# A change to a kernel

A Trainium2 kernel in raw Bass. Each change is traced through the code before it is run; then its result is given, and at the end why.

## The inputs

From the reference program:

~~~python
D_MODEL = 2048
BATCH = 1
SEQ = 256
DEPTH = 1
DEC_BATCH = 8
DEC_SEQ = 4
PAST_LEN = 1024
PAGE_SIZE = 128
GLA_HEADS = 4
GLA_DK = D_MODEL // 16
GLA_DV = D_MODEL // 8
GLA_GATE_RANK = 16
GLA_TAU = 16.0
GLA_CHUNK = 32
FOX_HEADS = 8
FOX_DH = D_MODEL // 16
Q_BLOCK = 128
N_GROUPS = 4
EXPERTS_PER_GROUP = 4
N_EXPERTS = N_GROUPS * EXPERTS_PER_GROUP
TOP_K_IN_GROUP = 2
D_EXPERT = D_MODEL // 4
RMS_EPS = 1e-6
GLA_KW = GLA_HEADS * GLA_DK
GLA_VW = GLA_HEADS * GLA_DV
FOX_W = FOX_HEADS * FOX_DH
IN_SPLIT = (GLA_KW, GLA_KW, GLA_VW, GLA_VW, GLA_GATE_RANK, FOX_W, FOX_W, FOX_W, FOX_HEADS, D_MODEL, D_MODEL)
D_IN = sum(IN_SPLIT)
kernel_name = 'hybrid_gla_fox_hmoe_step'
~~~

The reference program's inputs, by name, type and shape:

~~~text
x_prompt: float32 [1, 256, 2048]
x_sample: float32 [8, 4, 2048]
cache_k: float32 [1, 80, 128, 8, 128]
cache_v: float32 [1, 80, 128, 8, 128]
cache_logf: float32 [1, 80, 128, 8]
state_gla: float32 [1, 8, 4, 128, 256]
page_table: int32 [8, 8]
c_prompt: float32 [1, 2048]
c_sample: float32 [8, 2048]
w_ada: float32 [1, 2048, 12288]
b_ada: float32 [1, 12288]
g_norm1: float32 [1, 2048]
g_norm2: float32 [1, 2048]
g_final: float32 [2048]
w_in: float32 [1, 2048, 10264]
w_a2: float32 [1, 16, 512]
b_a: float32 [1, 512]
b_f: float32 [1, 8]
g_gla_norm: float32 [1, 256]
w_up_a: float32 [1, 1024, 2048]
w_up_b: float32 [1, 1024, 2048]
w_out: float32 [1, 2048, 2048]
w_grp: float32 [1, 2048, 4]
b_grp: float32 [1, 4]
w_exp: float32 [1, 2048, 16]
b_exp: float32 [1, 16]
w_gate_e: float32 [1, 16, 2048, 512]
w_up_e: float32 [1, 16, 2048, 512]
w_down_e: float32 [1, 16, 512, 2048]
~~~

## The kernel

This version passes the check below. Parts that the changes do not touch are left out, as marked.

~~~python
from contextlib import ExitStack
import concourse.bass as bass
from concourse import mybir
ALU = mybir.AluOpType
ACT = mybir.ActivationFunctionType
AX = mybir.AxisListType
F32 = mybir.dt.float32
I32 = mybir.dt.int32
P = 128
D = 2048
KT = D // P
TP = 256
DB, DT = 8, 4
TS = DB * DT
T = TP + TS
NC = 1 + DB
H_A, DV = 4, 256
VB = DV // P
H_B = 8
PAST, PAGE = 1024, 128
NPG = PAST // PAGE
# ... lines 22 to 24 left out
TT = 96
# ... lines 26 to 30 left out
SCALE = float(P) ** -0.5
BIG = 1e30
N_SMALL = 10
# ... lines 34 to 38 left out
COL_GA = COL_FB + 8
COL_GB = COL_GA + D
# ... lines 41 to 54 stand in the diff
        "table_ready list_ready").split(),
}
def ds(i, n):
    return bass.ds(i, n)
def build(nc, io, out):
    with ExitStack() as ctx:
        made = {}
        def sem(name):
            if name not in made:
                made[name] = ctx.enter_context(nc.semaphore(name))
            return made[name]
        reached = {name: 0 for name in STEPS}
        def step(name):
            for engine, names in STEPS.items():
                if name in names:
                    return sem(engine), names.index(name) + 1
        def reach(name):
            s, n = step(name)
            engine = [e for e, names in STEPS.items() if name in names][0]
            assert n == reached[engine] + 1, name
            reached[engine] = n
            return s
        def sb(name, shape, dt=F32):
# ... lines 78 to 82 left out
        work2 = sb("work2", [P, 2976])
        ident = sb("ident", [P, P])
        ones = sb("ones", [P, P])
        fox_mask = sb("fox_mask", [P, P])
        new_mask = sb("new_mask", [P, TS])
        own_seq = sb("own_seq", [P, DB])
# ... lines 89 to 93 left out
        ms = sb("ms", [P, T])
        brow = sb("brow", [1, 20])
        bfc = sb("bfc", [H_B, 1])
        ptab = sb("ptab", [1, DB * NPG], I32)
        fT = sb("fT", [H_B, T])
        shifted = sb("shifted", [P, TS])
        wtab = sb("wtab", [1, 2 + NWIN], I32)
# ... lines 101 to 106 stand in the diff
            return ring[:, (s % SLOTS) * SLOT:(s % SLOTS + 1) * SLOT]
        def ztile(i, n=1):
            return z[:, i * T:(i + n) * T].rearrange("p (n t) -> p n t", t=T)
        qa, ka, va, ra = ztile(0, 4), ztile(4, 4), ztile(8, 8), ztile(16, 8)
        qb, kb, vb = ztile(24, 8), ztile(32, 8), ztile(40, 8)
        oaT, obT, mgT = ztile(0, 8), qb, ztile(8, 16)
# ... lines 113 to 151 left out
        w3 = z[:, 8 * T:24 * T]
        kbTok = w3[:, 0:2048].rearrange("p (c n) -> p c n", c=2)
        prob = w3[:, 2048:2048 + 768].rearrange("p (c n) -> p c n", c=2)
        probT = w3[:, 2816:2816 + 768].rearrange("p (c n) -> p c n", c=2)
        lfTok = w3[:, 3600:3600 + 24].rearrange("p (c n) -> p c n", c=3)
        st_p = w3[:, 3640:3640 + 16]
        kbS = work2[0:TS, 0:1024]
# ... lines 159 to 175 stand in the diff
        x2tok = z[:, 3 * D:6 * D].rearrange("p (c n) -> p c n", c=3)
        iota_pos = z[:, 13312:13312 + T]
        before = z[0:TT, 13600:13600 + TT]
        blank = z[0:W, 13696:13696 + 4 * NWIN].rearrange("p (w n) -> p w n", n=4)
        rt = work2[0:TT, 1024:2300]
        rrow = work2[0:1, 2300:2300 + NE * NWIN].rearrange("p (w e) -> p w e", e=NE)
        wrt = work2[:, 2480:2480 + KT * 20].rearrange("p (k n) -> p k n", n=20)
        entry = work2[0:TT, 2800:2800 + NT * 8].rearrange("p (c s n) -> p c s n", c=NT, s=2)
        pos_i = work2[0:TT, 2840:2840 + 2 * NT].bitcast(I32)
# ... lines 185 to 220 left out
            return 16 * (place(n) + 1)
        def used(n, turn):
# ... lines 223 to 228 stand in the diff
            sp.dma_start(c_in[0:1, :], io["c_prompt"]).then_inc(sem("c_loaded"), 16)
            sp.dma_start(c_in[1:NC, :], io["c_sample"]).then_inc(sem("c_loaded"), 16)
            def load(dst, src):
                sp.dma_start(dst, src).then_inc(sem("small_loaded"), 16)
            load(bada_rows, io["b_ada"].rearrange("a (r n) -> (a r) n", n=P))
            for n, name in enumerate(("g_norm1", "g_norm2")):
                load(vec_rows[n * 16:(n + 1) * 16, :], io[name].rearrange("a (r n) -> (a r) n", n=P))
            load(vec_rows[32:48, :], io["g_final"].rearrange("(r n) -> r n", n=P))
# ... lines 237 to 242 left out
            sp.dma_start(x_in[:, 0:2, :], io["x_prompt"].rearrange("a (c p) n -> p (a c) n", p=P)).then_inc(sem("x_loaded"), 16)
            sp.dma_start(x_in[0:TS, 2, :], io["x_sample"].rearrange("b t n -> (b t) n")).then_inc(sem("x_loaded"), 16)
# ... lines 245 to 268 left out
            def pages(b, s):
                name = ("cache_k", "cache_v")[s // 2]
                for n in range(4):
                    pg = sp.value_load(ptab[0:1, ds(b * NPG + (s % 2 * 4 + n), 1)], min_val=0, max_val=io["cache_k"].shape[1] - 1)
# ... lines 273 to 325 left out
            for half in range(2):
                sp.dma_start(listed[half * W:(half + 1) * W, :], entries.rearrange("(p w) n -> p (w n)", p=W)).then_inc(sem("listed"), 16)
# ... lines 328 to 346 left out
        def _(pool):
# ... lines 348 to 351 left out
            pool.memset(own_seq[:, :], 1.0)
# ... lines 353 to 356 left out
            pool.affine_select(out=ident[:, :], in_=ident[:, :], compare_op=ALU.not_equal, fill=1.0,
                               base=0, pattern=[[-1, P]], channel_multiplier=1).then_inc(sem("ident_ready"), 1)
            pool.affine_select(out=fox_mask[:, :], in_=fox_mask[:, :], compare_op=ALU.is_ge, fill=-BIG, base=0,
# ... lines 360 to 370 stand in the diff
                                   pattern=[[-DT, DB]], channel_multiplier=1)
                pool.drain()
                pool.affine_select(out=o, in_=o, compare_op=ALU.is_ge, fill=0.0, base=DT - 1,
                                   pattern=[[DT, DB]], channel_multiplier=-1)
                pool.drain()
            pool.iota(ramp[:, :], pattern=[[-1, 4]], base=4, channel_multiplier=0, allow_small_or_imprecise_dtypes=True)
            pool.drain()
            pool.sem_inc(sem("consts_ready"), 1)
            pool.wait_ge(*step("vec_turned"))
            with pool.Fori(0, 2) as i:
# ... lines 381 to 386 stand in the diff
            for n, b in enumerate(LEVELS):
                v = level_mask[:, n, :].rearrange("p (m two t) -> p m two t", two=2, t=b)[:, :, 1, :]
                pool.memset(v, 1.0)
                pool.drain()
                pool.affine_select(out=v, in_=v, compare_op=ALU.is_ge, fill=0.0, base=0,
                                   pattern=[[-2 * b, P // (2 * b)], [0, b]], channel_multiplier=1)
                pool.drain()
                pool.affine_select(out=v, in_=v, compare_op=ALU.is_ge, fill=0.0, base=b - 1,
                                   pattern=[[2 * b, P // (2 * b)], [0, b]], channel_multiplier=-1)
# ... lines 396 to 405 left out
            pool.dma_start(out["v_prompt"][0, 0].rearrange("(c p) h d -> p c (h d)", p=P), vbTok).then_inc(sem("kv_stored"), 16)
            pool.dma_start(out["k_sample"][0].rearrange("b t h d -> (b t) (h d)"), kbS).then_inc(sem("kv_stored"), 16)
# ... lines 408 to 415 stand in the diff
                pool.drain()
                pool.tensor_scalar(oaT[:, n, :], oaT[:, n, :], vcol[:, V_GG + n % 2:V_GG + n % 2 + 1], None, ALU.mult)
            pool.drain()
# ... lines 419 to 431 stand in the diff
                               pattern=[[1, TT]], channel_multiplier=-1)
            for s in range(4):
                pool.iota(entry[:, :, :, s], pattern=[[TT if s == 0 else 2 * TT, NT], [0 if s == 0 else 2 * T, 2]], base=1 if s == 3 else 0,
                          channel_multiplier=1 if s == 0 else 2, allow_small_or_imprecise_dtypes=True)
            pool.memset(blank, 0.0)
            pool.drain()
            for s in (2, 3):
                pool.iota(blank[:, :, s], pattern=[[0, NWIN]], base=4 * T + (s - 2), channel_multiplier=2, allow_small_or_imprecise_dtypes=True)
# ... lines 440 to 473 left out
        def _(pe):
            def mm(o, lhsT, rhs, start, stop, free=False):
                return nc.tensor.matmul(o, lhsT, rhs, start=start, stop=stop, skip_group_check=free)
# ... lines 477 to 480 left out
            def tr(o, i):
                n = i.shape[0]
                return nc.tensor.transpose(o, i, ident[0:n, 0:n])
# ... lines 484 to 500 left out
            pe.wait_ge(sem("small_loaded"), 16 * N_SMALL)
# ... lines 502 to 526 left out
            pe.wait_ge(sem("h1_ready"), 1)
            pe.wait_ge(sem("mod_ready"), 2)
            def win_round(i, late_too):
# ... lines 530 to 560 left out
                if late_too:
                    pe.wait_ge(sem("mod_ready"), i + 2)
                    turn(i + 2, 2, 6)
            with pe.Fori(0, 2) as i:
                win_round(i, True)
# ... lines 566 to 571 stand in the diff
            last.then_inc(reach("lra_fb_ready"), 1)
            pe.wait_ge(*step("lra_copied"))
# ... lines 574 to 578 left out
            last.then_inc(reach("za_ready"), 1)
# ... lines 580 to 595 left out
            pe.wait_ge(sem("mod_ready"), 5)
# ... lines 597 to 599 left out
            pe.wait_ge(*step("za_read"))
            for n in range(8):
                last = tr(ps[0:TS, n // 4, (n % 4) * P:(n % 4 + 1) * P], va[:, n, TP:T])
            last.then_inc(reach("va_turned"), 1)
            pe.wait_ge(*step("va_copied"))
# ... lines 605 to 729 left out
            pe.wait_ge(sem("fox_out"), H_B)
            for g in range(2):
                for c in range(4):
# ... lines 733 to 780 stand in the diff
                score(b, 2)
                score(b, 3)
# ... lines 783 to 811 stand in the diff
                            else:
# ... lines 813 to 819 stand in the diff
                sample_sequence(b, True)
            sample_sequence(DB - 1, False)
            pe.wait_ge(sem("o_all_ready"), DB + 1)
            for g in range(2):
                last = tr(ps[:, 0, g * P:(g + 1) * P], o_all[:, g, :])
# ... lines 825 to 842 left out
            pe.wait_ge(sem("merged"), 17)
# ... lines 844 to 959 left out
        def _(act):
            def f(o, i, func, **kw):
                return nc.scalar.activation(o, i, func, **kw)
            act.wait_ge(sem("w_small_clear"), 1)
            act.dma_start(w_small[:, :, 0:16], io["w_in"][0, :, COL_LRA:COL_LRA + 16].rearrange("(k p) n -> p k n", p=P)).then_inc(sem("w_small_loaded"), 16)
            act.dma_start(w_small[:, :, 32:40], io["w_in"][0, :, COL_FB:COL_FB + 8].rearrange("(k p) n -> p k n", p=P)).then_inc(sem("w_small_loaded"), 16)
# ... lines 966 to 970 left out
            act.wait_ge(*step("ms1_ready"))
            f(ms[:, :], ms[:, :], ACT.Sqrt).then_inc(reach("root1_ready"), 1)
            for j in range(2):
                act.wait_ge(sem("mod_summed"), j + 1)
                f(mod_row[:, j, :], ps[:, j, :], ACT.Copy).then_inc(sem("mod_row_ready"), 1)
            for k in range(KT):
                act.wait_ge(sem("h1_scaled"), k + 1)
                f(hT[:, k, 0:TP], hT[:, k, 0:TP], ACT.Identity, bias=modT[:, k, 0:1]).then_inc(sem("h1_shifted"), 1)
            def win_round(i, late_too):
                for n in range(1, 12, 2):
                    act.wait_ge(sem("win_tile"), i * 12 + (n + 1))
                    f(z[:, ds(i * (12 * T) + n * T, T)], ps[:, n % 6, 0:T], ACT.Copy).then_inc(sem("win_bank_free1"), 1)
                    if n == 11 and late_too:
                        act.wait_ge(sem("mod_summed"), i + 3)
                        act.wait_ge(sem("mod_turned"), i + 2)
                        f(mod_row[:, 2, :], ps[:, 7, :], ACT.Copy).then_inc(sem("mod_row_ready"), 1)
            with act.Fori(0, 2) as i:
                win_round(i, True)
            with act.Fori(2, 4) as i:
                win_round(i, False)
            act.wait_ge(*step("lra_fb_ready"))
            act.dma_start(wa2, io["w_a2"][0]).then_inc(sem("wa2_loaded"), 16)
            act.wait_ge(sem("za_abs"), 1)
            f(buf[0], buf[0], ACT.Exp, scale=-1.0).then_inc(reach("za_exp"), 1)
# ... lines 995 to 1001 stand in the diff
                f(mod_row[:, 2, :], ps[:, 7, :], ACT.Copy).then_inc(sem("mod_row_ready"), 1)
            copy_mod_row(4)
            for n, b in enumerate(LEVELS):
                act.wait_ge(sem("level_rel"), n + 1)
                tt = T if b <= 2 else TP
                for m, half in ((0, 1), (1, 0)):
                    v = level_pair(n)[m][:, :, 0:tt].rearrange("p h (n two t) -> p h n two t", two=2, t=b)[:, :, :, half, :]
                    last = f(v, v, ACT.Exp)
                last.then_inc(sem("level_exp"), 1)
            act.wait_ge(*step("decay_rel"))
            f(buf[2], buf[2], ACT.Exp)
            f(buf[3], buf[3], ACT.Exp)
            f(decay, decay, ACT.Exp).then_inc(reach("decay_exp"), 1)
# ... lines 1015 to 1020 left out
            act.wait_ge(sem("state_updated"), DB)
            f(sig8, ra, ACT.Sigmoid).then_inc(reach("ra_sig"), 1)
            for h in range(H_B):
# ... lines 1024 to 1026 left out
                for q in range(2):
                    lo, n = q * P, P * (q + 1)
                    last = f(prob[:, h % 2, lo:lo + n], ps[:, 1 + h % 2, lo:lo + n], ACT.Exp,
# ... lines 1030 to 1056 stand in the diff
            with act.Fori(0, 4) as g:
                for n in (0, 1, 2, 3, 8, 9, 10, 11):
                    act.wait_ge(sem("up_tile"), g * 16 + (n + 1))
                    m = n if n < 4 else n - 4
                    if n == 0:
                        act.wait_ge(sem("merged"), g * 4 + 1)
                    f(sig_ab[:, m, :], ps[:, n % 8, 0:T], ACT.Sigmoid).then_inc(sem("gate_sig"), 1)
            act.wait_ge(sem("merged"), 17)
            act.dma_start(wrt[:, :, 0:4], io["w_grp"][0].rearrange("(k p) n -> p k n", p=P)).then_inc(sem("router_loaded"), 16)
            act.dma_start(wrt[:, :, 4:20], io["w_exp"][0].rearrange("(k p) n -> p k n", p=P)).then_inc(sem("router_loaded"), 16)
# ... lines 1067 to 1070 left out
            f(ms[:, :], ms[:, :], ACT.Sqrt).then_inc(reach("root2_ready"), 1)
            for k in range(KT):
                act.wait_ge(sem("h2_scaled"), k + 1)
                f(hT[:, k, 0:TP], hT[:, k, 0:TP], ACT.Identity, bias=modT[:, 48 + k, 0:1]).then_inc(sem("h2_shifted"), 1)
            for n in range(12):
                act.wait_ge(sem("htok_turned"), n + 1)
                f(hTok[:, n // 4, (n % 4) * 512:(n % 4 + 1) * 512], ps[0:TT, 2 + n % 4, :], ACT.Copy).then_inc(sem("htok_copied"), 1)
            act.wait_ge(sem("rt_shifted"), 1)
            f(rt[:, 400:412], rt[:, 400:412], ACT.Exp).then_inc(sem("rt_exp"), 1)
            act.wait_ge(sem("rt_shifted"), 2)
            f(rt[:, 420:423], rt[:, 420:423], ACT.Exp).then_inc(sem("rt_exp"), 1)
            for n in range(12):
                t = P if n < 8 else TS
                act.wait_ge(sem("x2_turned"), n + 1)
                f(x2tok[0:t, n // 4, (n % 4) * 512:(n % 4 + 1) * 512], ps[0:t, 2 + n % 4, :], ACT.Copy).then_inc(sem("x2_turned_copied"), 1)
            for n in range(8):
                act.wait_ge(sem("gate_turned"), n + 1)
                o, t = (gate_p, P) if n < 4 else (gate_s, TS)
                f(o[:, (n % 4) * 512:(n % 4 + 1) * 512], ps[0:t, 2 + n % 4, :], ACT.Copy).then_inc(sem("gate_copied"), 1)
# ... lines 1090 to 1097 left out
            with act.Fori(0, windows) as it:
                act.wait_ge(*used(MOE + 2, it))
                act.wait_ge(*used(MOE + 3, it))
                f(sg, ps[0:W, 0, :], ACT.Sigmoid).then_inc(sem("sg_ready"), 1)
                copy_rows(it + 2)
            for c in range(3):
                n = P if c < 2 else TS
                act.wait_ge(sem("x3_ready"), c + 1)
                f(y_b[0:n, c, :], y_a[0:n, c, :], ACT.Square, accum_out=tok_ss[0:n, c:c + 1]).then_inc(sem("x3_squared"), 1)
                act.wait_ge(sem("x3_squared"), c + 1)
                f(tok_rs[0:n, c:c + 1], tok_ss[0:n, c:c + 1], ACT.Sqrt, scale=1.0 / D, bias=eps_col[0:n]).then_inc(sem("x3_root"), 1)
        @block.vector
        def _(v):
            def tt(o, a, b, op):
                return nc.vector.tensor_tensor(o, a, b, op)
            def tsc(o, a, s1, s2, op0, op1=None):
                return nc.vector.tensor_scalar(o, a, s1, s2, op0) if op1 is None else nc.vector.tensor_scalar(o, a, s1, s2, op0, op1)
            def stt(o, a, s, b, op0, op1):
                return nc.vector.scalar_tensor_tensor(out=o, in0=a, scalar=s, in1=b, op0=op0, op1=op1)
            def copy(o, a):
# ... lines 1118 to 1124 stand in the diff
            v.wait_ge(*step("c_sig_ready"))
            tt(c_in[0:NC, :], c_in[0:NC, :], c_sig[0:NC, :], ALU.mult).then_inc(reach("c_silu"), 1)
            nc.vector.memset(cT, 0.0)
            v.drain()
            v.wait_ge(*step("c_turned"))
            copy(cT[:, :, 0:NC], ps[:, 5, 0:KT * NC].rearrange("p (k c) -> p k c", c=NC)).then_inc(reach("cT_ready"), 1)
# ... lines 1131 to 1133 left out
            v.wait_ge(*step("ss1_ready"))
            tsc(ms[:, :], ps[:, 4, 0:T], 1.0 / D, EPS, ALU.mult, ALU.add).then_inc(reach("ms1_ready"), 1)
            v.wait_ge(*step("root1_ready"))
            nc.vector.reciprocal(rstd[:, :], ms[:, :])
            v.wait_ge(*step("vec_turned"))
            copy(vcol[:, 0:150], ps[:, 6, 0:150])
            v.drain()
            def add_bias(section, bank):
# ... lines 1142 to 1146 left out
                bias = vcol[:, at].rearrange("p (c t) -> p t c", c=4).unsqueeze(3).to_broadcast([P, 4, 4, NC])
                tt(o, s, bias, ALU.add).then_inc(sem("mod_ready"), 1)
            for j in range(2):
                add_bias(j, 3 + j)
            v.wait_ge(sem("mod_ready"), 2)
            def modulate(tag, shift, scale, gain):
# ... lines 1153 to 1164 left out
                for k in range(KT):
                    stt(hT[:, k, 0:TP], xT[:, k, 0:TP], mod_a[:, k, 0:1], rstd[:, 0:TP], ALU.mult, ALU.mult).then_inc(sem(f"{tag}_scaled"), 1)
            modulate("h1", 0, KT, V_G1)
            def win_round(i, late_too):
                for n in range(0, 12, 2):
                    v.wait_ge(sem("win_tile"), i * 12 + (n + 1))
                    copy(z[:, ds(i * (12 * T) + n * T, T)], ps[:, n % 6, 0:T]).then_inc(sem("win_bank_free0"), 1)
                if late_too:
                    add_bias(i + 2, 6)
            with v.Fori(0, 2) as i:
# ... lines 1175 to 1180 stand in the diff
            copy(lraT, ps[0:16, 6, 0:T]).then_inc(reach("lra_copied"), 1)
            v.wait_ge(*step("za_ready"))
            for h in range(H_A):
                last = tsc(la[:, h, :], ps[:, h, 0:T], vcol[:, V_BA + h:V_BA + h + 1], None, ALU.add)
            last.then_inc(reach("za_read"), 1)
            v.drain()
            def log_sigmoid(x, e, a, b, c, tag, scale):
                tsc(e, x, -1.0, None, ALU.mult)
# ... lines 1189 to 1215 left out
            v.sem_inc(reach("logf_ready"), 1)
# ... lines 1217 to 1231 left out
            v.sem_inc(reach("va_copied"), 1)
# ... lines 1233 to 1295 left out
            v.sem_inc(reach("decay_rel"), 1)
# ... lines 1297 to 1308 left out
            v.sem_inc(reach("kt_copied"), 1)
# ... lines 1310 to 1389 left out
            for i in range(H_B + 1):
# ... lines 1391 to 1401 left out
                if 1 <= i <= H_B:
# ... lines 1403 to 1407 left out
                    for q in range(2):
                        lo, n = q * P, P * (q + 1)
                        tsc(prob[:, h % 2, lo:lo + n], prob[:, h % 2, lo:lo + n], den[:, q:q + 1], None, ALU.mult)
# ... lines 1411 to 1415 left out
                    copy(probT[:, h % 2, :], ps[:, 3, 0:3 * P]).then_inc(sem("fox_pt"), 1)
                    v.wait_ge(sem("fox_pv"), h + 1)
# ... lines 1418 to 1494 stand in the diff
            v.wait_ge(*step("o_all_turned"))
            copy(obT[:, :, TP:T].rearrange("p (g c) t -> p g c t", g=2), ps[:, 0, 0:2 * P].rearrange("p (g c t) -> p g c t", g=2, c=4))
# ... lines 1497 to 1499 left out
            with v.Fori(0, 4) as g:
                for half in range(2):
                    for t in range(4):
                        v.wait_ge(sem("gate_sig"), g * 8 + (4 * half + t + 1))
                        v.sem_inc(sem("up_bank_free"), 1)
                    for t in range(4):
# ... lines 1506 to 1510 left out
                        if half:
                            tt(mgT[:, ds(g * 4 + t, 1), :].rearrange("p a t -> p (a t)"), sig_ab[:, t, :], sig_ab[:, m, :], ALU.add)\
                                .then_inc(sem("merged"), 1)
# ... lines 1514 to 1526 left out
            tsc(ms[:, :], ps[:, 7, 0:T], 1.0 / D, EPS, ALU.mult, ALU.add).then_inc(reach("ms2_ready"), 1)
# ... lines 1528 to 1687 left out
def kernel(**inputs):
# ... lines 1689 to 1693 left out
    arrays, io, out = {}, {}, {}
    for name in _INS:
        a = _np.ascontiguousarray(inputs[name])
        arrays[f"in_{name}_dram"] = a
        io[name] = nc.dram_tensor(f"in_{name}_dram", a.shape, _mybir.dt.from_np(a.dtype), kind="ExternalInput").ap()
    for name, shape in _OUTS:
# ... lines 1700 to 1703 left out
~~~

## The check

Each version is built for the chip and then run in the instruction-level simulator with its race detector on. The run must end, and the outputs must be finite and agree with the reference within bounds. A version can fail by a data race, a semaphore race, a deadlock, NaN or inf, wrong values, a read of memory that it has not written, or a refusal by the build. The simulator fills memory that was never written with NaN and refuses most reads of bytes that still belong to an earlier tile.

## Change 1, to the kernel above

~~~diff
--- before.py
+++ after.py
@@ -41,14 +41,14 @@
 LEVELS = (64, 32, 16, 8, 4, 2, 1)
 STEPS = {
     "pe_step": (
-        "c_turned ss1_ready vec_turned lra_fb_ready za_ready va_turned kt_turned state1_ready "
+        "c_turned ss1_ready vec_turned past_summed lra_fb_ready za_ready va_turned kt_turned state1_ready "
         "oa_ready update2_ready os_own_ready os_state_ready os_turned ss_a_ready lf_turned "
         "s_new_ready o_all_turned ss2_ready logits_ready rank_ready").split(),
     "act_step": (
         "c_sig_ready root1_ready za_exp zf_exp q_scaled decay_exp oa_squared root_a_ready "
         "ra_sig root2_ready").split(),
     "dve_step": (
-        "c_silu cT_ready ms1_ready lra_copied za_read logf_ready va_copied decay_rel "
+        "c_silu cT_ready ms1_ready forgets_ready past_ready lra_copied za_read logf_ready va_copied decay_rel "
         "decayed_ready kt_copied state1_copied oa_copied gla_prompt_ready update2_used os_summed "
         "gla_sample_ready os_turned_copied gla_scratch_free ms_a_ready rs_a_ready rs_a_inverted "
         "kv_tok_ready f_ready s_new_copied ob_ready work_free ms2_ready member_ready pos_ready "
@@ -101,6 +101,7 @@
         eps_col = vcol[:, 150:151]
         h_rows = nc.dram_tensor("h_rows", [T, D], F32).ap()
         entries = nc.dram_tensor("entries", [W * NWIN, 4], F32).ap()
+        r_rows = nc.dram_tensor("r_rows", [DB * H_B * NPG, PAGE], F32).ap()
         y_rows = nc.dram_tensor("y_rows", [2 * NROW, D // 2], F32).ap()
         ps = ctx.enter_context(nc.psum_tensor("ps", [P, 8, 512], F32))
         def slot(s):
@@ -159,17 +160,18 @@
         vbS = work2[0:TS, 1024:2048]
         ktR = wk[:, 0:8 * 512].rearrange("p (n t) -> p n t", n=8)
         pS = wk[:, 4096:4096 + 2 * 1056].rearrange("p (g n) -> p g n", g=2)
+        r_rep = z[:, 32 * T:32 * T + 2 * PAST].rearrange("p (g n) -> p g n", g=2)
+        pE = z[:, 32 * T + 2 * PAST:32 * T + 2 * PAST + 2 * 1056].rearrange("p (g n) -> p g n", g=2)
         pTS = w3[:, 1280:3328].rearrange("p (g n t) -> p g n t", g=2, n=8)
         pTN = w3[0:TS, 3328:3584].rearrange("p (g t) -> p g t", g=2)
-        s_new = w3[:, 4200:4264].rearrange("p (g t) -> p g t", g=2)
         o_all = w3[:, 4300:4556].rearrange("p (g t) -> p g t", g=2)
-        fn_r = w3[:, 4560:4562]
         nfT = w3[0:H_B, 3700:3700 + T]
-        after = w3[:, 4000:4000 + P]
-        lf_in = w3[:, 0:64].rearrange("p (n h) -> p n h", h=H_B)
-        lf_a = w3[:, 64:128].rearrange("p (n h) -> p n h", h=H_B)
-        lf_b = w3[:, 128:192].rearrange("p (n h) -> p n h", h=H_B)
-        rT = w3[0:H_B, 256:256 + PAST]
+        lf_in = work2[:, 512:1024].rearrange("p (b n h) -> p b n h", b=DB, h=H_B)
+        lf_p = work2[:, 1024:1536].rearrange("p (b h n) -> p b h n", b=DB, h=H_B)
+        lf_b = work2[:, 512:1024].rearrange("p (b h n) -> p b h n", b=DB, h=H_B)
+        lf_p2, lf_b2 = (work2[:, o:o + 512].rearrange("p (a m) -> p a m", a=4) for o in (1024, 512))
+        r_all = work2[:, 512:1024].rearrange("p (a n) -> p a n", a=4)
+        after = ms[:, 0:P]
         st_s = w3[:, 200:232]
         sig_ab = work2[:, 0:8 * T].rearrange("p (n t) -> p n t", t=T)
         hTok = z[0:TT, 0:NT * D].rearrange("p (c n) -> p c n", c=NT)
@@ -223,6 +225,11 @@
             return sem(f"ring_free{n % SLOTS}"), turn + (freed(n) + 1)
         def later_place(m):
             return place(UP + m % 2) - LATER + m // 2
+        def key_bank(n):
+            return 5 if n == 15 else 4 + n % 3
+        def key_bank_copied(n):
+            before_n = [m for m in range(n - 16, n) if key_bank(m % 16) == key_bank(n)][-1]
+            return before_n % 2, 8 + before_n // 2 + 1
         block = ctx.enter_context(nc.Block())
         @block.sync
         def _(sp):
@@ -360,11 +367,11 @@
                                pattern=[[-1, P]], channel_multiplier=1)
             for h in range(4):
                 m = new_mask[32 * h:32 * h + 32, :]
-                pool.affine_select(out=m, in_=m, compare_op=ALU.is_ge, fill=-BIG, base=0,
+                pool.affine_select(out=m, in_=m, compare_op=ALU.is_ge, fill=BIG, base=0,
                                    pattern=[[-1, TS]], channel_multiplier=1)
                 pool.drain()
                 pool.affine_select(out=m.rearrange("p (b j) -> p b j", j=DT), in_=m.rearrange("p (b j) -> p b j", j=DT),
-                                   compare_op=ALU.is_ge, fill=-BIG, base=DT - 1,
+                                   compare_op=ALU.is_ge, fill=BIG, base=DT - 1,
                                    pattern=[[DT, DB], [0, DT]], channel_multiplier=-1)
                 o = own_seq[32 * h:32 * h + 32, :]
                 pool.affine_select(out=o, in_=o, compare_op=ALU.is_ge, fill=0.0, base=0,
@@ -381,6 +388,18 @@
                 for k in range(KT):
                     pool.wait_ge(sem(f"late_free{k % 2}"), i * 8 + (k // 2 + 1))
                     pool.dma_start(late[:, k % 2, :], io["w_ada"][0, k * P:(k + 1) * P, ds(i * D + 2 * D, D)]).then_inc(sem(f"late_full{k % 2}"), 16)
+            pool.wait_ge(sem("small_loaded"), 16 * N_SMALL)
+            pool.wait_ge(sem("mod_ready"), 2)
+            with pool.Fori(0, DB) as b:
+                for n in range(NPG):
+                    pg = pool.value_load(ptab[0:1, ds(b * NPG + n, 1)], min_val=0, max_val=io["cache_k"].shape[1] - 1)
+                    pool.dma_start(lf_in[:, ds(b, 1), n, :].rearrange("p a h -> p (a h)"),
+                                   io["cache_logf"][0, ds(pg, 1)].rearrange("a p h -> (a p) h")).then_inc(sem("lf_loaded"), 16)
+            pool.wait_ge(sem("h1_ready"), 1)
+            pool.affine_select(out=after, in_=ones[:, :], compare_op=ALU.is_gt, fill=0.0, base=0,
+                               pattern=[[-1, P]], channel_multiplier=1).then_inc(sem("after_ready"), 1)
+            pool.wait_ge(*step("past_ready"))
+            pool.dma_start(r_rows.rearrange("(a p) n -> p a n", p=P), r_all).then_inc(sem("r_stored"), 16)
             pool.wait_ge(*step("lra_fb_ready"))
             pool.memset(level_mask, 0.0)
             pool.drain()
@@ -408,8 +427,6 @@
             pool.dma_start(out["v_sample"][0].rearrange("b t h d -> (b t) (h d)"), vbS).then_inc(sem("kv_stored"), 16)
             pool.dma_start(out["logf_prompt"][0, 0].rearrange("(c p) h -> p c h", p=P), lfTok[:, 0:2, :]).then_inc(sem("kv_stored"), 16)
             pool.dma_start(out["logf_sample"][0].rearrange("b t h -> (b t) h"), lfTok[0:TS, 2, :]).then_inc(sem("kv_stored"), 16)
-            pool.affine_select(out=after, in_=ones[:, :], compare_op=ALU.is_gt, fill=0.0, base=0,
-                               pattern=[[-1, P]], channel_multiplier=1).then_inc(sem("after_ready"), 1)
             pool.wait_ge(*step("rs_a_inverted"))
             for n in range(8):
                 pool.tensor_tensor(oaT[:, n, :], oaT[:, n, :], rs4[:, n // 2, :], ALU.mult)
@@ -419,13 +436,15 @@
             pool.tensor_tensor(oaT, oaT, sig8, ALU.mult)
             pool.drain()
             pool.sem_inc(sem("oa_final"), 1)
-            pool.wait_ge(sem("small_loaded"), 16 * N_SMALL)
+            pool.wait_ge(sem("r_stored"), 16)
+            pool.wait_ge(*step("s_new_copied"))
+            r_heads = r_rows.rearrange("(m n) k -> m (n k)", n=NPG)
             with pool.Fori(0, DB) as b:
-                for n in range(NPG):
-                    pg = pool.value_load(ptab[0:1, ds(b * NPG + n, 1)], min_val=0, max_val=io["cache_k"].shape[1] - 1)
-                    if n == 0:
-                        pool.wait_ge(sem("lf_used"), b + 1)
-                    pool.dma_start(lf_in[:, n, :], io["cache_logf"][0, ds(pg, 1)].rearrange("a p h -> (a p) h")).then_inc(sem("lf_loaded"), 16)
+                for g in range(2):
+                    pool.wait_ge(sem(f"r_rep_free{g}"), b + 1)
+                    for c in range(4):
+                        pool.dma_start(r_rep[32 * c:32 * c + 32, g, :],
+                                       r_heads[ds(b * H_B + (4 * g + c), 1), :].to_broadcast([32, PAST])).then_inc(sem(f"r_rep_full{g}"), 16)
             pool.wait_ge(*step("ob_ready"))
             pool.iota(iota_pos[:, :], pattern=[[1, T]], base=0, channel_multiplier=0, allow_small_or_imprecise_dtypes=True)
             pool.affine_select(out=before, in_=ones[0:TT, 0:TT], compare_op=ALU.is_gt, fill=0.0, base=0,
@@ -566,6 +585,12 @@
             with pe.Fori(2, 4) as i:
                 win_round(i, False)
             pe.wait_ge(sem("mod_ready"), 4)
+            pe.wait_ge(*step("forgets_ready"))
+            pe.wait_ge(sem("after_ready"), 1)
+            for a in range(4):
+                mm(ps[:, 7, a * P:(a + 1) * P], lf_p2[:, a, :], after[:, :], True, False)
+                last = mm(ps[:, 7, a * P:(a + 1) * P], lf_b2[:, a, :], ones[:, :], False, True)
+            last.then_inc(reach("past_summed"), 1)
             pe.wait_ge(sem("w_small_loaded"), 32)
             for k in range(KT):
                 last = mm(ps[0:40, 6, 0:T], w_small[:, k, :], hT[:, k, :], k == 0, k == KT - 1)
@@ -733,48 +758,33 @@
                     h = 4 * g + c
                     o = ps[32 * c:32 * c + 32, 0, g * TS:(g + 1) * TS]
                     mm(o, qb[:, h, TP:T], kb[:, h, TP:T], True, False)
-                    mm(o, ident[0:H_B, h:h + 1].to_broadcast([H_B, TS]), nfT[:, TP:T], False, False)
-                    mm(o, fT[:, TP:T], ident[0:H_B, h:h + 1].to_broadcast([H_B, TS]), False, True)
-                    last = mm(ps[32 * c:32 * c + 32, 1, g:g + 1], fT[:, TP:T], ident[0:H_B, h:h + 1], True, True)
+                    last = mm(o, ident[0:H_B, h:h + 1].to_broadcast([H_B, TS]), fT[:, TP:T], False, True)
             last.then_inc(reach("s_new_ready"), 1)
             pe.wait_ge(*step("s_new_copied"))
-            pe.wait_ge(sem("after_ready"), 1)
-            def past_forgets(b):
-                pe.wait_ge(sem("lf_summed"), b + 1)
-                for n in range(NPG):
-                    o = ps[0:H_B, 6 + n // 4, (n % 4) * PAGE:(n % 4 + 1) * PAGE]
-                    mm(o, lf_in[:, n, :], after[:, :], True, False)
-                    last = mm(o, lf_b[:, n, :], ones[:, :], False, True)
-                last.then_inc(sem("r_ready"), 1)
             def turn_keys(b, r):
                 g, half = r % 2, r // 2
                 if g == 0:
                     pe.wait_ge(sem(f"kv_full{half}"), b * 64 + 64)
                 for c in range(4):
                     n = 4 * r + c
-                    pe.wait_ge(sem("kt_copied%d" % (c % 2)), b * 8 + (n // 2 + 1))
+                    e, count = key_bank_copied(n)
+                    pe.wait_ge(sem(f"kt_copied{e}"), b * 8 + count)
                     w = slot(half)
                     for pgi in range(4):
-                        last = tr(ps[:, 4 + c % 2, pgi * PAGE:(pgi + 1) * PAGE],
+                        last = tr(ps[:, key_bank(n), pgi * PAGE:(pgi + 1) * PAGE],
                                   w[:, pgi * 1024 + (4 * g + c) * P:pgi * 1024 + (4 * g + c + 1) * P])
                     last.then_inc(sem("kt_turned_s"), 1)
                 if g == 1:
                     release("kt_turned_s", b * 16 + 4 * (r + 1), half)
             def score(b, r):
                 g, half = r % 2, r // 2
-                pe.wait_ge(sem("kt_copied0"), b * 8 + (2 * (r + 1) + 1))
-                pe.wait_ge(sem("kt_copied1"), b * 8 + (2 * (r + 1) + 1))
+                pe.wait_ge(sem("kt_copied0"), b * 8 + (8 + 2 * (r + 1)))
+                pe.wait_ge(sem("kt_copied1"), b * 8 + (8 + 2 * (r + 1)))
                 for c in range(4):
-                    mm(ps[32 * c:32 * c + 32, 2 * g + half, :], qb[:, 4 * g + c, TP:T], ktR[:, 4 * (r % 2) + c, :], True, False)
-                for c in range(4):
-                    h = 4 * g + c
-                    last = mm(ps[32 * c:32 * c + 32, 2 * g + half, :], ident[0:H_B, h:h + 1].to_broadcast([H_B, TS]),
-                              rT[:, half * 512:(half + 1) * 512], False, True)
+                    last = mm(ps[32 * c:32 * c + 32, 2 * g + half, :], qb[:, 4 * g + c, TP:T], ktR[:, 4 * (r % 2) + c, :], True, True)
                 last.then_inc(sem("s_scored"), 1)
             def sample_sequence(b, more):
-                pe.wait_ge(sem("r_copied"), b + 1)
                 score(b, 0)
-                pe.wait_ge(sem("o_all_ready"), b + 1)
                 turn_keys(b, 2)
                 score(b, 1)
                 turn_keys(b, 3)
@@ -783,29 +793,23 @@
                 if more:
                     turn_keys(b + 1, 0)
                     turn_keys(b + 1, 1)
+                pe.wait_ge(sem("o_all_ready"), b + 1)
                 for g in range(2):
                     pe.wait_ge(sem("s_prob"), b * 2 + (g + 1))
                     for q in range(2):
-                        if g:
-                            pe.wait_ge(sem("pt_copied"), b * 5 + (q + 1))
                         for n in range(4):
-                            last = tr(ps[:, 6 + q, n * P:(n + 1) * P], pS[:, g, (4 * q + n) * P:(4 * q + n + 1) * P])
+                            last = tr(ps[:, 2 * g + q, n * P:(n + 1) * P], pE[:, g, (4 * q + n) * P:(4 * q + n + 1) * P])
                         last.then_inc(sem("pt_turned"), 1)
-                pe.wait_ge(sem("pt_copied"), b * 5 + 3)
-                for g in range(2):
-                    last = tr(ps[0:TS, 6, g * P:(g + 1) * P], pS[:, g, PAST:PAST + TS])
-                last.then_inc(sem("pt_turned"), 1)
-                pe.wait_ge(sem("pt_copied"), b * 5 + 5)
-                if more:
-                    past_forgets(b + 1)
+                    tr(ps[0:TS, 7, (2 + g) * P:(3 + g) * P], pE[:, g, PAST:PAST + TS]).then_inc(sem("pt_turned"), 1)
                 for s in (2, 3):
                     pe.wait_ge(sem(f"kv_full{s}"), b * 64 + 64)
-                pe.wait_ge(sem("kt_copied1"), b * 8 + (13 if more else 9))
                 for g in range(2):
+                    pe.wait_ge(sem("pt_copied0"), b * 4 + 2 * (g + 1))
+                    pe.wait_ge(sem("pt_copied1"), b * 2 + (g + 1))
                     for n in range(NPG + 1):
                         for c in range(4):
                             h = 4 * g + c
-                            o = ps[32 * c:32 * c + 32, 5, g * P:(g + 1) * P]
+                            o = ps[32 * c:32 * c + 32, 7, g * P:(g + 1) * P]
                             if n < NPG:
                                 v = slot(2 + n // 4)[:, (n % 4) * 1024 + h * P:(n % 4) * 1024 + (h + 1) * P]
                                 last = mm(o, pTS[:, g, n, 32 * c:32 * c + 32], v, n == 0, False)
@@ -813,7 +817,6 @@
                                 last = mm(o, pTN[:, g, 32 * c:32 * c + 32], vbS[:, h * P:(h + 1) * P], False, True)
                 last.then_inc(sem("o_b_ready"), 1)
                 release("o_b_ready", b + 1, 2, 3)
-            past_forgets(0)
             turn_keys(0, 0)
             turn_keys(0, 1)
             with pe.Fori(0, DB - 1) as b:
@@ -995,7 +998,8 @@
             act.wait_ge(sem("zf_abs"), 1)
             f(ms[0:H_B, :], ms[0:H_B, :], ACT.Exp, scale=-1.0).then_inc(reach("zf_exp"), 1)
             f(qa, qa, ACT.Copy, scale=SCALE)
-            f(qb, qb, ACT.Copy, scale=SCALE).then_inc(reach("q_scaled"), 1)
+            f(qb[:, :, 0:TP], qb[:, :, 0:TP], ACT.Copy, scale=SCALE)
+            f(qb[:, :, TP:T], qb[:, :, TP:T], ACT.Copy, scale=-SCALE).then_inc(reach("q_scaled"), 1)
             def copy_mod_row(sec):
                 act.wait_ge(sem("mod_summed"), sec + 1)
                 act.wait_ge(sem("mod_turned"), sec)
@@ -1030,27 +1034,29 @@
                              bias=st_p[:, 4 * (h % 2) + q:4 * (h % 2) + q + 1],
                              accum_out=st_p[:, 8 + 4 * (h % 2) + q:8 + 4 * (h % 2) + q + 1])
                 last.then_inc(sem("fox_exp"), 1)
-            def copy_keys(b, r, used):
-                for n in range(4 * r + 1, 4 * r + 4, 2):
+            def copy_keys(b, used, *batches):
+                for n in batches:
                     act.wait_ge(sem("kt_turned_s"), b * 16 + (n + 1))
                     if used is not None:
                         act.wait_ge(sem("s_scored"), used)
-                    f(ktR[:, 4 * (r % 2) + n % 4, :], ps[:, 5, :], ACT.Copy).then_inc(sem("kt_copied1"), 1)
+                    f(ktR[:, 4 * (n // 4 % 2) + n % 4, :], ps[:, key_bank(n), :], ACT.Copy).then_inc(sem("kt_copied1"), 1)
             def sample_sequence(b, more):
-                for r in (2, 3):
-                    copy_keys(b, r, b * 4 + (r - 1))
+                copy_keys(b, b * 4 + 1, 9, 11)
+                copy_keys(b, b * 4 + 2, 13, 15)
                 for g in range(2):
                     act.wait_ge(sem("s_max"), b * 2 + (g + 1))
-                    f(pS[:, g, 0:PAST].rearrange("p (a n) -> p a n", a=2), ps[:, 2 * g:2 * g + 2, :], ACT.Exp,
-                      bias=st_s[:, 4 * g:4 * g + 1], accum_out=st_s[:, 4 * g + 1:4 * g + 2])
-                    f(pS[:, g, PAST:PAST + TS], s_new[:, g, :], ACT.Exp,
-                      bias=st_s[:, 4 * g + 3:4 * g + 4], accum_out=st_s[:, 4 * g + 2:4 * g + 3]).then_inc(sem("s_prob"), 1)
+                    f(pE[:, g, :], pS[:, g, :], ACT.Exp, scale=-1.0, bias=st_s[:, 4 * g:4 * g + 1],
+                      accum_out=st_s[:, 24 + g:25 + g]).then_inc(sem("s_prob"), 1)
+                    if more and g == 0:
+                        copy_keys(b + 1, b * 4 + 3, 1)
                 if more:
-                    for r in (0, 1):
-                        copy_keys(b + 1, r, b * 4 + (3 + r))
+                    copy_keys(b + 1, b * 4 + 3, 3)
+                    copy_keys(b + 1, b * 4 + 4, 5, 7)
+                for g in range(2):
+                    act.wait_ge(sem("pt_turned"), b * 6 + (3 * g + 2))
+                    f(pTS[:, g, 4:8, :], ps[:, 2 * g + 1, :].rearrange("p (n t) -> p n t", n=4), ACT.Copy).then_inc(sem("pt_copied1"), 1)
             act.wait_ge(sem("oa_final"), 1)
-            for r in (0, 1):
-                copy_keys(0, r, None)
+            copy_keys(0, None, 1, 3, 5, 7)
             with act.Fori(0, DB - 1) as b:
                 sample_sequence(b, True)
             sample_sequence(DB - 1, False)
@@ -1118,7 +1124,7 @@
                 return nc.vector.tensor_copy(o, a)
             for name, n in (("late_free0", 1), ("late_free1", 1), ("win_bank_free0", 3), ("win_bank_free1", 3),
                             ("up_bank_free", 8), ("gate_up_read", 1),
-                            ("merged", 1), ("o_all_ready", 1), ("kt_copied0", 1), ("kt_copied1", 1),
+                            ("merged", 1), ("o_all_ready", 1), ("kt_copied0", 8), ("kt_copied1", 8), ("r_rep_free0", 1), ("r_rep_free1", 1),
                             *((f"ring_free{s}", 1) for s in range(SLOTS)),
                             ("y_bank_free", 1), ("y_out_free", 1)):
                 v.sem_inc(sem(name), n)
@@ -1175,6 +1181,17 @@
                 win_round(i, True)
             with v.Fori(2, 4) as i:
                 win_round(i, False)
+            v.wait_ge(sem("lf_loaded"), 16 * DB * NPG)
+            copy(lf_p, lf_in.rearrange("p b n h -> p b h n"))
+            v.drain()
+            nc.vector.memset(lf_b[:, :, :, NPG - 1], 0.0)
+            v.drain()
+            for n in range(NPG - 2, -1, -1):
+                tt(lf_b[:, :, :, n], lf_b[:, :, :, n + 1], lf_p[:, :, :, n + 1], ALU.add)
+                v.drain()
+            v.sem_inc(reach("forgets_ready"), 1)
+            v.wait_ge(*step("past_summed"))
+            tsc(r_all, ps[:, 7, :].rearrange("p (a n) -> p a n", a=4), -1.0, None, ALU.mult).then_inc(reach("past_ready"), 1)
             v.wait_ge(*step("lra_fb_ready"))
             v.wait_ge(sem("small_loaded"), 16 * N_SMALL)
             tsc(fT[:, :], ps[32:40, 6, 0:T], bfc[:, 0:1], None, ALU.add)
@@ -1418,77 +1435,51 @@
                     copy(obT[:, h, 0:TP], ps[:, 4 + h % 2, 0:TP]).then_inc(sem("fox_out"), 1)
             v.wait_ge(sem("kv_stored"), 6 * 16)
             v.wait_ge(sem("oa_final"), 1)
-            v.sem_inc(sem("lf_used"), 1)
             v.wait_ge(*step("s_new_ready"))
-            tt(s_new, ps[:, 0, 0:2 * TS].rearrange("p (g t) -> p g t", g=2), new_mask[:, :].unsqueeze(1).to_broadcast([P, 2, TS]), ALU.add)
-            copy(fn_r, ps[:, 1, 0:2])
+            tt(pS[:, :, PAST:PAST + TS], ps[:, 0, 0:2 * TS].rearrange("p (g t) -> p g t", g=2),
+               new_mask[:, :].unsqueeze(1).to_broadcast([P, 2, TS]), ALU.add)
             nc.vector.memset(o_all, 0.0)
             v.drain()
+            nc.vector.tensor_reduce(st_s[:, 16:18], pS[:, :, PAST:PAST + TS], AX.X, ALU.min)
+            v.drain()
             v.sem_inc(reach("s_new_copied"), 1)
-            def sum_forgets(b):
-                v.wait_ge(sem("lf_loaded"), b * (16 * NPG) + 16 * NPG)
-                nc.vector.memset(lf_b[:, NPG - 1:NPG, :], 0.0)
-                v.drain()
-                for n in range(NPG - 2, -1, -1):
-                    tt(lf_b[:, n, :], lf_b[:, n + 1, :], lf_in[:, n + 1, :], ALU.add)
-                    v.drain()
-                v.sem_inc(sem("lf_summed"), 1)
-            def copy_forgets(b):
-                v.wait_ge(sem("r_ready"), b + 1)
-                copy(rT.rearrange("p (a n) -> p a n", a=2), ps[0:H_B, 6:8, :]).then_inc(sem("r_copied"), 1)
-                v.sem_inc(sem("lf_used"), 1)
-            def copy_keys(b, r, used):
-                for n in range(4 * r, 4 * r + 4, 2):
+            def copy_keys(b, used, *batches):
+                for n in batches:
                     v.wait_ge(sem("kt_turned_s"), b * 16 + (n + 1))
                     if used is not None:
                         v.wait_ge(sem("s_scored"), used)
-                    copy(ktR[:, 4 * (r % 2) + n % 4, :], ps[:, 4, :]).then_inc(sem("kt_copied0"), 1)
+                    copy(ktR[:, 4 * (n // 4 % 2) + n % 4, :], ps[:, key_bank(n), :]).then_inc(sem("kt_copied0"), 1)
             def sample_sequence(b, more):
-                for r in (2, 3):
-                    copy_keys(b, r, b * 4 + (r - 1))
+                copy_keys(b, b * 4 + 1, 8, 10)
+                copy_keys(b, b * 4 + 2, 12, 14)
                 for g in range(2):
-                    m = st_s[:, 4 * g:4 * g + 1]
                     v.wait_ge(sem("s_scored"), b * 4 + (3 + g))
-                    nc.vector.tensor_reduce(st_s[:, 16 + 4 * g:17 + 4 * g], ps[:, 2 * g:2 * g + 2, :], AX.XY, ALU.max)
-                    nc.vector.tensor_reduce(st_s[:, 17 + 4 * g:18 + 4 * g], s_new[:, g, :], AX.X, ALU.max)
-                    v.drain()
-                    tt(st_s[:, 16 + 4 * g:17 + 4 * g], st_s[:, 16 + 4 * g:17 + 4 * g], fn_r[:, g:g + 1], ALU.add)
-                    v.drain()
-                    tt(st_s[:, 18 + 4 * g:19 + 4 * g], st_s[:, 16 + 4 * g:17 + 4 * g], st_s[:, 17 + 4 * g:18 + 4 * g], ALU.max)
-                    v.drain()
-                    tsc(st_s[:, 4 * g + 3:4 * g + 4], st_s[:, 18 + 4 * g:19 + 4 * g], -1.0, None, ALU.mult)
-                    tt(m, fn_r[:, g:g + 1], st_s[:, 18 + 4 * g:19 + 4 * g], ALU.subtract)
+                    v.wait_ge(sem(f"r_rep_full{g}"), b * 64 + 64)
+                    v.sem_inc(sem("score_seen"), 1)
+                    nc.vector.tensor_tensor_reduce(pS[:, g, 0:PAST].rearrange("p (a n) -> p a n", a=2), ps[:, 2 * g:2 * g + 2, :],
+                                                   r_rep[:, g, :].rearrange("p (a n) -> p a n", a=2), 1.0, st_s[:, 16 + g:17 + g],
+                                                   ALU.add, ALU.min, st_s[:, 4 * g:4 * g + 1])
                     v.drain()
                     v.sem_inc(sem("s_max"), 1)
+                    v.sem_inc(sem(f"r_rep_free{g}"), 1)
                 if more:
-                    for r in (0, 1):
-                        copy_keys(b + 1, r, b * 4 + (3 + r))
-                    sum_forgets(b + 1)
-                for n in range(5):
-                    v.wait_ge(sem("pt_turned"), b * 5 + (n + 1))
-                    if n < 4:
-                        last = copy(pTS[:, n // 2, 4 * (n % 2):4 * (n % 2) + 4, :], ps[:, 6 + n % 2, :].rearrange("p (n t) -> p n t", n=4))
-                    else:
-                        last = copy(pTN, ps[0:TS, 6, 0:2 * P].rearrange("p (g t) -> p g t", g=2))
-                    last.then_inc(sem("pt_copied"), 1)
-                if more:
-                    copy_forgets(b + 1)
+                    copy_keys(b + 1, b * 4 + 3, 0, 2)
+                    copy_keys(b + 1, b * 4 + 4, 4, 6)
                 for g in range(2):
-                    tt(st_s[:, 24 + g:25 + g], st_s[:, 4 * g + 1:4 * g + 2], st_s[:, 4 * g + 2:4 * g + 3], ALU.add)
-                v.drain()
-                nc.vector.reciprocal(st_s[:, 24:26], st_s[:, 24:26])
-                v.drain()
-                tsc(st_s[:, 26:28], st_s[:, 24:26], own_seq[:, ds(b, 1)], None, ALU.mult)
+                    v.wait_ge(sem("pt_turned"), b * 6 + (3 * g + 1))
+                    copy(pTS[:, g, 0:4, :], ps[:, 2 * g, :].rearrange("p (n t) -> p n t", n=4)).then_inc(sem("pt_copied0"), 1)
+                    v.wait_ge(sem("pt_turned"), b * 6 + (3 * g + 3))
+                    copy(pTN[:, g, :], ps[0:TS, 7, (2 + g) * P:(3 + g) * P]).then_inc(sem("pt_copied0"), 1)
+                nc.vector.reciprocal(st_s[:, 26:28], st_s[:, 24:26])
+                v.drain()
+                tsc(st_s[:, 26:28], st_s[:, 26:28], own_seq[:, ds(b, 1)], None, ALU.mult)
                 v.drain()
                 v.wait_ge(sem("o_b_ready"), b + 1)
                 for g in range(2):
-                    last = stt(o_all[:, g, :], ps[:, 5, g * P:(g + 1) * P], st_s[:, 26 + g:27 + g], o_all[:, g, :], ALU.mult, ALU.add)
+                    last = stt(o_all[:, g, :], ps[:, 7, g * P:(g + 1) * P], st_s[:, 26 + g:27 + g], o_all[:, g, :], ALU.mult, ALU.add)
                 v.drain()
                 v.sem_inc(sem("o_all_ready"), 1)
-            sum_forgets(0)
-            copy_forgets(0)
-            for r in (0, 1):
-                copy_keys(0, r, None)
+            copy_keys(0, None, 0, 2, 4, 6)
             with v.Fori(0, DB - 1) as b:
                 sample_sequence(b, True)
             sample_sequence(DB - 1, False)
~~~

### Trace

1. Hunks, in order.
   - STEPS gains `past_summed`, `forgets_ready` and `past_ready`.
   - DRAM `r_rows` is added, [512, 128].
   - `r_rep` and `pE` are views of `z`. `lf_in`, `lf_p`, `lf_b` and `r_all` are views of `work2` columns 512:1536. `after` moves into `ms`.
   - `key_bank` and `key_bank_copied` spread key turns over banks 4 to 6.
   - `new_mask` fills with `BIG`.
   - Pool loads all forget pages early, builds `after`, stores `r_all`, and later broadcasts rows into `r_rep`.
   - PE sums the past in bank 7. Scores lose the forget matmuls. `pE` turns go to banks 0 to 3 and to bank 7 columns 256:512, with the output in bank 7 columns 0:256.
   - ACT negates the sample queries, does one Exp per g, and copies half of `pTS`.
   - DVE pre-seeds `kt_copied*` with 8, computes the suffix sums, does a fused add and min, and copies `pTN` per g.

2. Step names against `reach`. PE's new `past_summed` follows `vec_turned` and precedes `lra_fb_ready`, both in the list and in code. On DVE, `forgets_ready` and `past_ready` come after `ms1_ready` and before `lra_copied`. The order assertion holds.

3. Past sums. `lf_p` is (b h n), so column m is b*64+h*8+n, and slice a covers columns a*128 onward. `after` keeps 1 where row − column > 0, so out[m, i] sums the positions after i. The `lf_b2` matmul adds all later pages: `lf_b[7]` is 0, `lf_b[6]` is `lf_p[7]`, down to `lf_b[0]`. `lf_b` shares bytes with `lf_in`, but the copy into `lf_p` and `v.drain()` come first. In bank 7 each of the four groups is finished before the next start, so clearing bits of the bank harms none. DVE reads bank 7 before `lra_copied`, for which PE waits. The arithmetic closes.

4. Signs. The sample `qb` is scaled by `-SCALE` and `r_all` is multiplied by −1, so `pS` is −(qk + r). The new part is −qk + F_k + mask. The query's own F_q is a row constant in both parts and cancels in the softmax. Exp with `scale=-1.0` and the minimum as bias gives exp(s − max). `accum_out` covers all 1056 columns, including the new ones kept in `pS` across trips. No value fault.

5. Could the key banks deadlock? For n=0, the last earlier use of bank 4 is m=−4, giving e=0 and count 8−2+1=7; the seed of 8 passes at b=0, and at b=3 the wait is 31, which is batch 12 of b=2 (8+16+7). For n=1 the predecessor is −1 (batch 15), count 8. For n=3 it is 0, count 9. For n=15 it is 13, count 15. `score(b, 0)` wants b*8+10: the seed plus two batches on each engine. For r=3 the wait is b*8+16, all eight. The counts agree.

6. `r_rep` exchange. Pool waits `r_rep_free{g}` at b+1 with a seed of 1, issues four DMAs (64), and DVE waits b*64+64. The next four go out only after DVE's increment for that b. No two trips' increments mix. `score_seen` has no waiter in the printed lines and cannot block. `r_rep` is `z` 9216:11264 and `pE` is 11264:13376, over the old kb and vb; `r_rep` is written after `s_new_copied`, which follows the sample matmuls. `iota_pos` at 13312 overlaps `pE`, but Pool writes it after `ob_ready`.

7. Does something order the `r_all` store against later users of `work2`? Pool issues `pool.dma_start(r_rows..., r_all).then_inc(sem("r_stored"), 16)`, reading columns 512:1024. The only `wait_ge` on this new semaphore is `pool.wait_ge(sem("r_stored"), 16)` after `oa_final`. `kbS = work2[0:TS, 0:1024]` shares the bytes on partitions 0 to 31, and Pool stores `kbS` to `out["k_sample"]` before reaching that wait. Thus `kbS` is written before that wait. `r_stored` is new, so no unchanged line names it. The Trainium skill's page on DMA says that the completion semaphore is the ordering available; issuing the transfer does not finish its read. That wait therefore does not order the write after the read. The writer's line is left out, but its place before the store is forced. In time the store has probably long ended.

8. Is bank 7 shared safely inside a sample sequence? PE, per g, ends with `tr(ps[0:TS, 7, (2 + g) * P:(3 + g) * P], ...)`, partitions 0 to 31, so quadrant 0. DVE reads it with `copy(pTN[:, g, :], ps[0:TS, 7, ...])` after `pt_turned` reaches b*6+3 and b*6+6.
   For b=0: at 3, DVE may read columns 256:384. PE meanwhile goes on to g=1 with only `s_prob` as its wait, and writes columns 384:512 of the same bank and quadrant. No wait on `pt_copied0` stands between them.

9. Does the output matmul add another such pair? PE waits `pt_copied0` at b*4+2 and `pt_copied1` at b*2+1 for g=0, then writes `ps[32 * c:32 * c + 32, 7, 0:128]`; c=0 is quadrant 0. DVE's copy of `pTN[:, 1, :]` from bank 7 is the fourth increment, b*4+4, which PE awaits only before g=1. At b=0, PE at count 2 streams 36 matmuls into bank 7 while DVE, next in its queue, copies `pTS` g=1 and then reads bank 7 quadrant 0. If `kv_full2` and `kv_full3` are already met, nothing else delays PE. The columns are disjoint, so the bytes stay right. The Trainium skill's PSUM page, however, states that a TensorE write and a VectorE read of one bank and quadrant collide even at disjoint columns. The removed code had `pe.wait_ge(sem("pt_copied"), b * 5 + 5)` before the outputs, put the turned new part in bank 6 and the output in bank 5; both protections are gone.

10. Remaining places. The `pE` turns into banks 0 to 3 follow `s_prob`; for g=1 that follows DVE's read of banks 2 and 3. In the next trip, score matmuls into banks 0 to 3 follow `o_b_ready` work that waited for both `pt_copied` counts. PE's bank 7 turns in trip b+1 follow `o_all_ready` at b+1, after DVE read the outputs. These close.

11. Weighing. Arithmetic, counts and addresses hold, and no wait cycle appears. One kind of unordered access remains: the bank 7 pairs of steps 8 and 9, repeated every sequence with real overlap likely. So a data race is the forecast.

Verdict before the run: it fails with a data race (chance of passing: 14 in 100).

### Result

The version failed with a data race.

~~~text
PsumBankConflict: PSUM bank conflict (core 0): DVE READ(ps) and the earlier PE WRITE(ps) both use PSUM bank 7, partitions 0-31, and nothing orders them: the earlier instruction is PE instruction #1801 and engine DVE is only synchronized with PE instructions through #1792.
Prior Instruction I-3424 :  PE Matmult out=[dt.float32@ps_set+3968:[[4096, 32], [1, 128]]] in=[dt.float32@ident_set:[[128, 128], [1, 128]], dt.float32@z_set+13344:[[13824, 128], [1, 32]]] start_tensor_calc=True stop_tensor_calc=True is_transpose=True tile_size=(128, 32) tile_position=(0, 0)  update:S[pt_turned]++1
Current Instruction I-6277 : DVE TensorCopy wait:S[pt_turned]>=R[DVE_tmp_6274] out=[dt.float32@z_set+5632:[[13824, 32], [1, 128]]] in=[dt.float32@ps_set+3840:[[4096, 32], [1, 128]]]  update:S[pt_copied0]++1
~~~

## Trying a fix

Step 8: the earlier write, I-3424, fills 3968, bank 7 column 384, the g=1 turn. I-6277 reads 3840, column 256, the g=0 turn. PE #1801 lies past DVE's #1792. Step 9's output write against the second `pTN` copy is the same slip and needs its own wait.

~~~diff
--- before.py
+++ after.py
@@ -801,9 +801,11 @@
                             last = tr(ps[:, 2 * g + q, n * P:(n + 1) * P], pE[:, g, (4 * q + n) * P:(4 * q + n + 1) * P])
                         last.then_inc(sem("pt_turned"), 1)
+                    if g:
+                        pe.wait_ge(sem("pt_copied0"), b * 4 + 2)
                     tr(ps[0:TS, 7, (2 + g) * P:(3 + g) * P], pE[:, g, PAST:PAST + TS]).then_inc(sem("pt_turned"), 1)
                 for s in (2, 3):
                     pe.wait_ge(sem(f"kv_full{s}"), b * 64 + 64)
                 for g in range(2):
-                    pe.wait_ge(sem("pt_copied0"), b * 4 + 2 * (g + 1))
+                    pe.wait_ge(sem("pt_copied0"), b * 4 + 4)
                     pe.wait_ge(sem("pt_copied1"), b * 2 + (g + 1))
                     for n in range(NPG + 1):
~~~

Count b*4+2 follows the g=0 `pTN` copy, and b*4+4 the g=1 copy, so PE writes bank 7 only after each read. DVE reaches those copies on turns and key batches PE has already issued, so no cycle forms. The new waits count one engine's increments in order. Step 7's store against `kbS` is untouched; the run had gone past that point without reporting it, which leaves a moderate risk of another hidden fault. Chance of passing: 84 in 100.

The patched version passed the check.

The pass bears out that ordering bank 7 removes the reported conflict; the patched version was not run on a chip. It cures the fault and keeps the new layout. It gives up the overlap of the g=0 output matmuls with DVE's g=1 copies, and makes the same wait at g=1 redundant. The second wait was never tested alone, and no run's message named its pair. No other unordered bank 7 pair shows in the printed lines.

## Why change 1 failed

The deciding rule is in the message: a TensorE write and a VectorE read of one bank and quadrant conflict when nothing orders them, disjoint columns included. The Trainium skill's PSUM page states that on the chip such accesses collide when they overlap in time. On a chip that raises the collision error and spoils reads; the chip was not run.

In the passing kernel both turns of the new part came before one `pt_turned` increment, so DVE's copy could not start between them, and PE awaited that copy before it went on.

The trace in hindsight. The forecast was right, and step 8 found the exact pair reported.

Step 10 has one false clause: bank 7 turns in trip b+1 follow "`o_all_ready` at b+1". The wait there is b+2, because the semaphore is seeded with 1 and trip b's increment makes b+2; its conclusion stands.

Step 9's second pair rests on printed lines, though the message does not name it; the patched version orders it too. Its clause "so the bytes stay right" is false for a chip: disjoint columns keep the write off the bytes read, but a read that collides with it can still return wrong data.

Step 7 rested on the left-out `kbS` writer. The patched version leaves the `r_all` store and the `r_stored` wait as they were and passes, so the checker did not object to them; whether a chip is safe there stays open (not run).

To carry over. When a change moves matmul or transpose results into a shared PSUM bank or splits one completion increment into several, check that each copy out is ordered before the next TensorE write to that bank and quadrant, even at other columns.
